# A change to a kernel

A Trainium2 kernel in Tile. Each change is traced through the code before it is run; then its result is given, and at the end why.

## The inputs

From the reference program:

~~~python
D_MODEL = 1024
BATCH = 1
SEQ = 1024
DEPTH = 1
CTX_LEN = 256
GRID_W = 64
N_MIXERS = 3
ALPHA = (2 * DEPTH) ** 0.25
BETA = (8 * DEPTH) ** -0.25
LN_EPS = 1e-6
RMS_EPS = 1e-6
N_MOD = 6
FFN_HIDDEN = -(-8 * D_MODEL // (3 * 256)) * 256
POOL_WINDOWS = (2, 4, 8, 16)
N_POOL_GROUPS = len(POOL_WINDOWS)
POOL_GROUP_DIM = D_MODEL // N_POOL_GROUPS
HGRN_HEAD_DIM = 128
HGRN_HEADS = D_MODEL // HGRN_HEAD_DIM
HGRN_CHUNK = 64
NA_HEAD_DIM = 64
NA_HEADS = D_MODEL // NA_HEAD_DIM
NA_ROWS = 8
NA_COLS = 16
NA_QBLOCK = 16
NA_KBAND = 32
N_POOL_LAYERS = len(range(0, DEPTH, N_MIXERS))
N_HGRN_LAYERS = len(range(1, DEPTH, N_MIXERS))
N_NA_LAYERS = len(range(2, DEPTH, N_MIXERS))
kernel_name = 'hybrid_pool_hgrn2_natten_dit_trunk'
_drawn_inputs = setup_inputs
def setup_inputs(seed: int = 0) -> dict:
    key = jax.random.key(seed)
    ks = jax.random.split(key, 20)
    D = D_MODEL
    F = FFN_HIDDEN
    GD = POOL_GROUP_DIM
    def nrm(k, shape, s):
        return jax.random.normal(k, shape, jnp.float32) * s
    return {
        'x': nrm(ks[0], (BATCH, SEQ, D), 1.0),
        'c': nrm(ks[1], (BATCH, D), 1.0),
        'ctx': nrm(ks[2], (BATCH, CTX_LEN, D), 1.0),
        'c_ctx': nrm(ks[3], (D,), 1.0),
        'mod_w': nrm(ks[4], (DEPTH, D, N_MOD * D), 0.5 * D ** -0.5),
        'mod_b': nrm(ks[5], (DEPTH, N_MOD * D), 0.02),
        'ln_g': 1.0 + nrm(ks[6], (DEPTH, 2, D), 0.02),
        'ln_b': nrm(ks[7], (DEPTH, 2, D), 0.02),
        'ffn_w_in': nrm(ks[8], (DEPTH, D, 2 * F), D ** -0.5),
        'ffn_w_out': nrm(ks[9], (DEPTH, F, D), BETA * F ** -0.5),
        'pool_w': nrm(ks[10], (N_POOL_LAYERS, N_POOL_GROUPS, GD, GD), BETA * GD ** -0.5),
        'pool_scale': 1.0 + nrm(ks[11], (N_POOL_LAYERS, D), 0.02),
        'hgrn_w_in': nrm(ks[12], (N_HGRN_LAYERS, D, 5 * D), D ** -0.5),
        'hgrn_lb_logits': 1.0 + nrm(ks[13], (2, DEPTH, D), 0.02),
        'hgrn_norm_w': 1.0 + nrm(ks[14], (N_HGRN_LAYERS, D), 0.02),
        'hgrn_w_out': nrm(ks[15], (N_HGRN_LAYERS, D, D), BETA * D ** -0.5),
        'na_w_qkv': nrm(ks[16], (N_NA_LAYERS, D, 3 * D), D ** -0.5),
        'na_rpb': nrm(ks[17], (N_NA_LAYERS, NA_HEADS, 2 * NA_ROWS - 1, 2 * NA_COLS - 1), 0.02),
        'na_w_out': nrm(ks[18], (N_NA_LAYERS, D, D), BETA * D ** -0.5),
    }
def setup_inputs(seed=0):
    import zlib
    import numpy as np
    out = dict(_drawn_inputs(seed))
    spreads = {}
    factors = {'mod_b': 4.471, 'pool_scale': 8.0}
    for name, (base, spread) in spreads.items():
        noise = np.random.default_rng([zlib.crc32(name.encode()), seed]).standard_normal(out[name].shape)
        drawn = base * np.exp(spread * noise) if base else spread * noise
        out[name] = __import__('jax').numpy.asarray(drawn.astype(out[name].dtype))
    for name, factor in factors.items():
        out[name] = (out[name] * factor).astype(out[name].dtype)
    return out
~~~

## The kernel

This version passes the check below. Lines that stand in the diff are not repeated here, as marked.

~~~python
from contextlib import ExitStack
import numpy as np
import concourse.bass as bass
import concourse.tile as tile
from concourse import mybir
from concourse._compat import with_exitstack
from concourse.masks import make_identity
F32 = mybir.dt.float32
F32R = mybir.dt.float32r
ACT = mybir.ActivationFunctionType
ALU = mybir.AluOpType
P = 128
D = 1024
T = 1024
F = 2816
KT = D // P
TT = T // P
NF = F // P
HALF = 512
# ... lines 20 to 31 stand in the diff
        m = np.zeros((T, T), np.float64)
        for i in t:
# ... lines 34 to 65 stand in the diff
        nc.tensor.matmul(ps, ll, rh, start=False, stop=last)
# ... lines 67 to 327 stand in the diff
    with tile.TileContext(nc) as tc:
        trunk_kernel(tc, *aps.values(), out)
    r = run_bass_kernel_spmd(nc, [{f"in_{k}": v for k, v in a.items()}], core_ids=[0])
    return r.results[0]["out_0"].reshape(1, T, D)
~~~

## The check

Each version is built for the chip and then run in the instruction-level simulator with its race detector on. The run must end, and the outputs must be finite and agree with the reference within bounds. A version can fail by a data race, a semaphore race, a deadlock, NaN or inf, wrong values, a read of memory that it has not written, or a refusal by the build. The simulator fills memory that was never written with NaN and refuses most reads of bytes that still belong to an earlier tile. Tile gives a tile its slot at its first write; tiles of one tag take their slots in the order in which the code first writes them, while other ready work may be reordered; a deadlock over slots is found when the kernel is built.

## Change 1, to the kernel above

~~~diff
--- before.py
+++ after.py
@@ -20,12 +20,16 @@
 ALPHA = 2.0**0.25
 LN_EPS = 1e-6
 WINDOWS = (2, 4, 8, 16)
-BAND = 144
+REACH = 8
+BAND = P + 2 * REACH
 SH1, SC1, G1, SH2, SC2, G2 = range(6)
-def pool_bands():
+ORDER = ((1, 2, 3, 4), (5, 6, 7, 0))
+N_CONST = 4 * BAND + 4 * 2 * REACH + 2 * 4
+def pool_constants():
     t = np.arange(T)
-    bands = np.zeros((P, 4, 3, BAND), np.float32)
-    sums = np.zeros((4, T), np.float32)
+    mid = np.zeros((P, 4, BAND), np.float32)
+    edge = np.zeros((P, 4, 2, REACH), np.float32)
+    sums = np.zeros((P, 2, 4), np.float32)
     for g, w in enumerate(WINDOWS):
         lo, hi = w // 2, w - 1 - w // 2
         start, end = np.clip(t - lo, 0, T), np.clip(t + hi + 1, 0, T)
@@ -34,32 +38,36 @@
             m[i, start[i] : end[i]] = 1.0 / (end[i] - start[i])
         m -= np.eye(T)
         m = m.astype(np.float32)
-        sums[g] = m.astype(np.float64).sum(1)
-        for kind, s in enumerate((0, 1, TT - 1)):
-            a, b = band_of(s)
-            bands[:, g, kind, : b - a] = m[a:b, s * P : (s + 1) * P].T
-    return bands, sums
-def band_of(s):
-    return max(0, s * P - 8), min(T, s * P + P + 8)
+        mid[:, g] = m[3 * P - REACH : 4 * P + REACH, 3 * P : 4 * P].T
+        edge[:, g, 0] = m[:REACH, :P].T
+        edge[:, g, 1] = m[T - REACH :, T - P :].T
+        s = m.astype(np.float64).sum(1)
+        sums[:, 0, g], sums[:, 1, g] = s[:P], s[T - P :]
+    return np.concatenate([q.reshape(P, -1) for q in (mid, edge, sums)], 1)
 @with_exitstack
 def trunk_kernel(ctx: ExitStack, tc: tile.TileContext, x, c, mod_w, mod_b, ln_g, ln_b, ffn_w_in, ffn_w_out,
-                 pool_w, pool_scale, bands, sums, out):
+                 pool_w, pool_scale, consts, out):
     nc = tc.nc
     keep = ctx.enter_context(tc.tile_pool(name="keep", bufs=1))
     ring = ctx.enter_context(tc.tile_pool(name="ring", bufs=1))
-    psum = ctx.enter_context(tc.tile_pool(name="psum", bufs=4, space=bass.MemoryType.PSUM))
-    def kb4(tag, name, bufs, dt=F32, shape=(P, 1024)):
+    psum = ctx.enter_context(tc.tile_pool(name="psum", bufs=8, space=bass.MemoryType.PSUM))
+    dram = ctx.enter_context(tc.tile_pool(name="dram", bufs=1, space=bass.MemoryType.DRAM))
+    def slot(tag, name, bufs, dt=F32, shape=(P, 1024)):
         return ring.tile(list(shape), dt, tag=tag, name=name, bufs=bufs)
     def stage(name, shape=(P, 1024)):
-        return kb4("stg", name, 4, F32, shape)
-    def row(name):
-        return kb4("row", name, 3)
-    def half_kb(name, dt=F32):
-        return ring.tile([P, HALF], dt, tag="tmp", name=name, bufs=4)
-    def bank_a(name):
-        return psum.tile([P, HALF], F32, tag="pa", name=name, bufs=4)
-    def bank_b(name):
-        return psum.tile([P, HALF], F32, tag="pb", name=name, bufs=4)
+        return slot("stg", name, 4, F32, shape)
+    def row(name, shape=(P, 1024)):
+        return slot("row", name, 3, F32, shape)
+    def half_row(name):
+        return slot("tmp", name, 4, F32, (P, HALF))
+    def wh_slot(name, dt=F32R, shape=(P, 4, 256)):
+        return slot("wh", name, 6, dt, shape)
+    def wl_slot(name, dt=F32R, shape=(P, 4, 256)):
+        return slot("wl", name, 6, dt, shape)
+    def bank(name):
+        return psum.tile([P, HALF], F32, tag="ps", name=name, bufs=8)
+    def small(name, shape, bufs=1, tag=None):
+        return keep.tile(list(shape), F32, tag=tag or name, name=name, bufs=bufs)
     def mm3(ps, lh, ll, rh, rl, first, last):
         nc.tensor.matmul(ps, lh, rh, start=first, stop=False)
         nc.tensor.matmul(ps, lh, rl, start=False, stop=False)
@@ -67,261 +75,406 @@
     def split(hi, lo, src):
         nc.scalar.copy(hi, src)
         nc.vector.tensor_tensor(lo, src, hi.bitcast(F32), ALU.subtract)
-    rows = keep.tile([72, P], F32, tag="rows", name="rows")
+    rows = small("rows", (72, P))
     nc.sync.dma_start(rows[0:8, :], c[0].rearrange("(j p) -> j p", p=P))
     nc.sync.dma_start(rows[8:56, :], mod_b.rearrange("(j p) -> j p", p=P))
     nc.sync.dma_start(rows[56:64, :], ln_g[0].rearrange("(j p) -> j p", p=P))
     nc.sync.dma_start(rows[64:72, :], ln_b[0].rearrange("(j p) -> j p", p=P))
-    xr = keep.tile([P, TT, D], F32, tag="xr", name="xr")
-    xv = x.rearrange("(i p) d -> p i d", p=P)
-    band = [kb4("al", f"band{j}", 3, F32, (P, 2, 3, BAND)) for j in range(2)]
-    for j in range(2):
-        nc.sync.dma_start(band[j], bands[:, 2 * j : 2 * j + 2])
-    for i in range(0, TT, 2):
-        nc.sync.dma_start(xr[:, i : i + 2, :], xv[:, i : i + 2, :])
-    ident = keep.tile([P, P], F32, tag="ident", name="ident")
+    cst = small("consts", (P, N_CONST))
+    nc.sync.dma_start(cst, consts)
+    mid = cst[:, : 4 * BAND].rearrange("p (g t) -> p g t", g=4)
+    edge = cst[:, 4 * BAND : 4 * BAND + 8 * REACH].rearrange("p (g e t) -> p g e t", g=4, e=2)
+    row_sum = cst[:, 4 * BAND + 8 * REACH :].rearrange("p (e g) -> p e g", e=2)
+    xr = [slot(f"xr{i}", f"x{i}", 1) for i in range(TT)]
+    for i in range(TT):
+        nc.sync.dma_start(xr[i], x[i * P : (i + 1) * P, :])
+    def pool_w_raw(tiles):
+        for j, w in enumerate(tiles):
+            nc.sync.dma_start(w, pool_w[2 * j : 2 * j + 2].rearrange("g (k p) d -> p (g k) d", p=P))
+        return tiles
+    wp = pool_w_raw([wh_slot("wp0", F32), wl_slot("wp1", F32)])
+    ident = small("ident", (P, P))
     make_identity(nc, ident)
-    ones = keep.tile([P, P], F32, tag="ones", name="ones")
+    ones = small("ones", (P, P))
     nc.gpsimd.memset(ones, 1.0)
-    eps = keep.tile([P, 1], F32, tag="eps", name="eps")
+    eps = small("eps", (P, 1))
     nc.gpsimd.memset(eps, LN_EPS)
-    cols = keep.tile([P, 72], F32, tag="cols", name="cols")
-    ps = bank_b("ps_cols")
+    cols = small("cols", (P, 72))
+    ps = bank("ps_cols")
     nc.tensor.transpose(ps[:, :72], rows, ident[:72, :72])
     nc.vector.tensor_copy(cols, ps[:, :72])
-    s_col = keep.tile([P, KT], F32, tag="s_col", name="s_col")
+    s_col = small("s_col", (P, KT))
     nc.scalar.activation(s_col, cols[:, 0:8], ACT.Silu)
-    hh = keep.tile([P, KT, T], F32R, tag="hh", name="pt_hi")
-    hl = keep.tile([P, KT, T], F32R, tag="hl", name="pt_lo")
-    def pool_transposed(ct, half):
-        g = ct // 2
-        ps = bank_a(f"ps_pt{ct}_{half}")
-        h0, h1 = half * HALF, (half + 1) * HALF
-        todo = [s for s in range(TT) if band_of(s)[0] < h1 and band_of(s)[1] > h0]
-        for n, s in enumerate(todo):
-            a, b = band_of(s)
-            lo, hi = max(a, h0), min(b, h1)
-            kind = 0 if s == 0 else 2 if s == TT - 1 else 1
-            nc.tensor.matmul(ps[:, lo - h0 : hi - h0], xr[:, s, ct * P : (ct + 1) * P],
-                             band[g // 2][:, g % 2, kind, lo - a : hi - a],
-                             start=n == 0, stop=n == len(todo) - 1, skip_group_check=True)
-        hi_ = hh[:, ct, h0:h1]
-        nc.scalar.copy(hi_, ps)
-        nc.vector.tensor_tensor(hl[:, ct, h0:h1], ps, hi_.bitcast(F32), ALU.subtract)
+    def half_pair(half, name, dt=F32R, shape=(P, KT, HALF)):
+        return [slot(f"h{q}{half}", f"{name}_{q}{half}", 1, dt, shape) for q in "hl"]
+    def pool_spans(half):
+        spans = []
+        pieces = ((P, 0), ) if half == 0 else ((5 * P, 0), (0, 3 * P))
+        for t0, c0 in pieces:
+            t1 = t0 + (HALF if half == 0 else 3 * P if c0 == 0 else P)
+            for s in range(TT):
+                a, b = max(s * P - REACH, REACH), min(s * P + P + REACH, T - REACH)
+                lo, hi = max(a, t0), min(b, t1)
+                if lo < hi:
+                    o = lo - (s * P - REACH)
+                    spans.append((s, c0 + lo - t0, c0 + hi - t0, lambda g, o=o, n=hi - lo: mid[:, g, o : o + n]))
+            if t0 == 0:
+                spans.append((0, c0, c0 + REACH, lambda g: edge[:, g, 0, :]))
+            if t1 == T:
+                spans.append((TT - 1, c0 + t1 - t0 - REACH, c0 + t1 - t0, lambda g: edge[:, g, 1, :]))
+        return spans
+    pt = [half_pair(half, "pt") for half in range(2)]
+    def pool_transposed(half, ct):
+        ps = bank(f"ps_pt{half}_{ct}")
+        spans = pool_spans(half)
+        for n, (s, a, b, rhs) in enumerate(spans):
+            nc.tensor.matmul(ps[:, a:b], xr[s][:, ct * P : (ct + 1) * P], rhs(ct // 2),
+                             start=n == 0, stop=n == len(spans) - 1, skip_group_check=True)
+        hi = pt[half][0][:, ct, :]
+        nc.scalar.copy(hi, ps)
+        nc.vector.tensor_tensor(pt[half][1][:, ct, :], ps, hi.bitcast(F32), ALU.subtract)
     for half in range(2):
         for ct in range(KT):
-            pool_transposed(ct, half)
-    def mod_sum(j):
+            pool_transposed(half, ct)
+    def mod_w_tile(j, k):
+        w = stage(f"mw{j}_{k}")
+        nc.sync.dma_start(w, mod_w[k * P : (k + 1) * P, j * D : (j + 1) * D])
+        return w
+    def accumulate(acc, w, k, first):
+        if first:
+            nc.vector.tensor_scalar(acc, w, s_col[:, k : k + 1], None, ALU.mult)
+        else:
+            nc.vector.scalar_tensor_tensor(acc, w, s_col[:, k : k + 1], acc, ALU.mult, ALU.add)
+    def mod_col(j, on_pe=()):
         acc = row(f"acc{j}")
+        ps = bank(f"ps_col{j}")
+        started = False
         for k in range(KT):
-            w = stage(f"mw{j}_{k}")
-            nc.sync.dma_start(w, mod_w[k * P : (k + 1) * P, j * D : (j + 1) * D])
-            if k == 0:
-                nc.vector.tensor_scalar(acc, w, s_col[:, 0:1], None, ALU.mult)
-            else:
-                nc.vector.scalar_tensor_tensor(acc, w, s_col[:, k : k + 1], acc, ALU.mult, ALU.add)
-        return acc
-    def mod_col(j, plus):
-        acc = mod_sum(j)
-        ps = bank_b(f"ps_col{j}")
+            w = mod_w_tile(j, k)
+            if k not in on_pe:
+                accumulate(acc, w, k, k == 0)
+                continue
+            for n in range(KT):
+                nc.tensor.matmul(ps[:, n : n + 1], w[:, n * P : (n + 1) * P], s_col[:, k : k + 1],
+                                 start=not started, stop=False, skip_group_check=True)
+                started = True
         for n in range(KT):
-            nc.tensor.matmul(ps[:, n : n + 1], acc[:, n * P : (n + 1) * P], ones[:, 0:1], start=True, stop=True)
-        col = keep.tile([P, KT], F32, tag=f"col{j}", name=f"col{j}")
-        nc.vector.scalar_tensor_tensor(col, ps[:, :KT], plus, cols[:, 8 + j * KT : 8 + (j + 1) * KT], ALU.add, ALU.add)
-        return col
+            nc.tensor.matmul(ps[:, n : n + 1], acc[:, n * P : (n + 1) * P], ones[:, 0:1],
+                             start=not started, stop=n == KT - 1, skip_group_check=True)
+            started = True
+        return ps[:, :KT]
     def mod_row(j):
-        acc = mod_sum(j)
-        nc.vector.tensor_tensor(acc[0:1, :], acc[0:1, :], seed_row(j), ALU.add)
+        acc = row(f"acc{j}")
+        seed = stage(f"seed{j}", (1, D))
+        nc.sync.dma_start(seed, mod_b[j * D : (j + 1) * D].rearrange("(o d) -> o d", o=1))
+        for k in range(KT):
+            accumulate(acc, mod_w_tile(j, k), k, k == 0)
+        nc.vector.tensor_tensor(acc[0:1, :], acc[0:1, :], seed, ALU.add)
         banks = []
         for h in range(2):
-            ps = bank_b(f"ps_row{j}_{h}")
+            ps = bank(f"ps_row{j}_{h}")
             nc.tensor.matmul(ps, ones, acc[:, h * HALF : (h + 1) * HALF], start=True, stop=True)
             banks.append(ps)
         return banks
-    def seed_row(j):
-        b = kb4("ol", f"seedrow{j}", 3, F32, (1, 1024))
-        nc.sync.dma_start(b, mod_b[j * D : (j + 1) * D].rearrange("(o d) -> o d", o=1))
-        return b
-    wp = [kb4("ah", f"wp{j}", 3, F32, (P, 4, 256)) for j in range(2)]
-    for j in range(2):
-        nc.sync.dma_start(wp[j], pool_w[2 * j : 2 * j + 2].rearrange("g (k p) d -> p (g k) d", p=P))
+    def bias_col(j):
+        return cols[:, 8 + j * KT : 8 + (j + 1) * KT]
+    sc1 = small("sc1", (P, KT))
+    nc.vector.scalar_tensor_tensor(sc1, mod_col(SC1, (5, 6, 7)), 1.0, bias_col(SC1), ALU.add, ALU.add)
+    wps = [[slot(f"wp{q}{j}", f"wps{q}{j}", 1, F32R, (P, 4, 256)) for j in range(2)] for q in "hl"]
+    for n in range(KT):
+        j, k = n // 4, n % 4
+        hi = wps[0][j][:, k, :]
+        nc.scalar.activation(hi, wp[j][:, k, :], ACT.Copy, scale=sc1[:, n : n + 1])
+        nc.vector.scalar_tensor_tensor(wps[1][j][:, k, :], wp[j][:, k, :], sc1[:, n : n + 1], hi.bitcast(F32),
+                                       ALU.mult, ALU.subtract)
+    def pooled(half, p):
+        banks = []
+        for h in range(2):
+            ps = bank(f"ps_ox{half}_{p}_{h}")
+            for g in (2 * h, 2 * h + 1):
+                dst = ps[:, (g % 2) * 256 : (g % 2 + 1) * 256]
+                for k in range(2):
+                    lh, ll = (q[:, 2 * g + k, p * P : (p + 1) * P] for q in pt[half])
+                    rh, rl = (q[h][:, 2 * (g % 2) + k, :] for q in wps)
+                    mm3(dst, lh, ll, rh, rl, k == 0, k == 1)
+            banks.append(ps)
+        return banks
+    def column_half(h):
+        return slice(h * HALF, (h + 1) * HALF)
+    ox = []
+    for p in range(4):
+        o = (wh_slot, wl_slot)[p % 2](f"ox{p}", F32, (P, 1024))
+        for h, ps in enumerate(pooled(0, p)):
+            nc.scalar.copy(o[:, column_half(h)], ps)
+        ox.append(o)
     psc = row("psc")
     nc.sync.dma_start(psc, pool_scale.partition_broadcast(P))
-    sums_sb = kb4("ol", "sums_sb", 3, F32, (1, 4, 2, P))
-    nc.sync.dma_start(sums_sb, sums)
-    sc1 = mod_col(SC1, 1.0)
-    wph = [kb4("ah", "wph0", 3, F32R, (P, 4, 256)), kb4("al", "wph1", 3, F32R, (P, 4, 256))]
-    wpl = [kb4("oh", "wpl0", 3, F32R, (P, 4, 256)), kb4("oh", "wpl1", 3, F32R, (P, 4, 256))]
-    sh1 = mod_col(SH1, 0.0)
-    vrow = kb4("ol", "vrow", 3, F32, (1, 1024))
-    for g in range(4):
-        ps = bank_b(f"ps_v{g}")
-        for k in range(2):
-            nc.tensor.matmul(ps[:1, :256], sh1[:, 2 * g + k : 2 * g + k + 1], wp[g // 2][:, 2 * (g % 2) + k, :],
-                             start=k == 0, stop=k == 1)
-        nc.vector.tensor_copy(vrow[:, g * 256 : (g + 1) * 256], ps[:1, :256])
-    for j in range(2):
-        for n in range(4):
-            w = wp[j][:, n, :]
-            nc.vector.tensor_scalar(w, w, sc1[:, 4 * j + n : 4 * j + n + 1], None, ALU.mult)
-        split(wph[j], wpl[j], wp[j])
-    pooled = []
-    for i in range(TT):
-        o = kb4(("wl", "wl", "wl", "wh", "wh", "wh", "al", "al")[i], f"ox{i}", 3)
-        for h in range(2):
-            ps = bank_a(f"ps_ox{i}_{h}")
-            for gg in range(2):
-                g = 2 * h + gg
-                dst = ps[:, gg * 256 : (gg + 1) * 256]
-                edge = i in (0, TT - 1)
-                for k in range(2):
-                    lh, ll = (q[:, 2 * g + k, i * P : (i + 1) * P] for q in (hh, hl))
-                    n = 2 * (g % 2) + k
-                    rh, rl = wph[g // 2][:, n, :], wpl[g // 2][:, n, :]
-                    mm3(dst, lh, ll, rh, rl, k == 0, k == 1 and not edge)
-                if edge:
-                    nc.tensor.matmul(dst, sums_sb[:, g, 0 if i == 0 else 1, :], vrow[:, g * 256 : (g + 1) * 256],
-                                     start=False, stop=True)
-            nc.scalar.copy(o[:, h * HALF : (h + 1) * HALF], ps)
-        pooled.append(o)
-    g1 = row("g1")
+    g1 = slot("g1", "g1", 1)
     for h, ps in enumerate(mod_row(G1)):
-        s = slice(h * HALF, (h + 1) * HALF)
-        nc.vector.tensor_tensor(g1[:, s], ps, psc[:, s], ALU.mult)
-    def layer_norm_stats(z, name):
-        st = keep.tile([P, 2, 6], F32, tag="st", name=f"st{name}", bufs=3)
-        for h in range(2):
-            nc.vector.bn_stats(st[:, h, :], z[:, h * HALF : (h + 1) * HALF])
-        mv = keep.tile([P, 4], F32, tag="mv", name=f"mv{name}", bufs=3)
-        nc.vector.bn_aggr(mv[:, 0:2], st)
+        nc.vector.tensor_tensor(g1[:, column_half(h)], ps, psc[:, column_half(h)], ALU.mult)
+    def rstd_of(mv):
         nc.scalar.activation(mv[:, 2:3], mv[:, 1:2], ACT.Sqrt, bias=eps[:, 0:1])
         nc.vector.reciprocal(mv[:, 3:4], mv[:, 2:3])
         return mv[:, 0:1], mv[:, 3:4]
-    for i in range(TT):
-        o = pooled[i]
-        z = xr[:, i, :]
-        nc.gpsimd.tensor_tensor(o, o, g1, ALU.mult)
+    xn_of = {}
+    def first_norm(i):
+        z = xr[i]
+        st = small(f"st{i}", (P, 2, 6), 3, "st")
+        for h in range(2):
+            nc.vector.bn_stats(st[:, h, :], z[:, column_half(h)])
+        mv = small(f"mv{i}", (P, 4), 3, "mv")
+        nc.vector.bn_aggr(mv[:, 0:2], st)
+        mu, rstd = rstd_of(mv)
+        nc.vector.tensor_scalar(z, z, mu, rstd, ALU.subtract, ALU.mult)
+        xn_of[i] = dram.tile([P, D], F32, tag=f"xn{i}", name=f"xn{i}", bufs=1)
+    def keep_rows(half):
+        for i in ORDER[half]:
+            nc.sync.dma_start(xn_of[i], xr[i])
+    gain = small("gain", (P, KT))
+    shift = small("shift", (P, KT))
+    def mod2_piece(q, on_pe):
+        ps = bank(f"ps_m2_{q}")
+        for n, j in enumerate((SC2, SH2)):
+            at = j * D + q * 256
+            tiles = []
+            for kh in range(2):
+                w = stage(f"m2_{j}_{q}_{kh}", (P, 4, 256))
+                nc.sync.dma_start(w, mod_w[kh * HALF : (kh + 1) * HALF, at : at + 256].rearrange(
+                    "(k p) n -> p k n", p=P))
+                tiles.append(w)
+            first = n == 0
+            if on_pe:
+                for k in range(KT):
+                    for m in range(2):
+                        nc.tensor.matmul(ps[:, 2 * n + m : 2 * n + m + 1],
+                                         tiles[k // 4][:, k % 4, m * P : (m + 1) * P], s_col[:, k : k + 1],
+                                         start=first and k == 0 and m == 0, stop=n == 1 and k == KT - 1 and m == 1,
+                                         skip_group_check=True)
+            else:
+                acc = small(f"acc2_{j}_{q}", (P, 256), 2, "acc2")
+                for k in range(KT):
+                    accumulate(acc, tiles[k // 4][:, k % 4, :], k, k == 0)
+                for m in range(2):
+                    nc.tensor.matmul(ps[:, 2 * n + m : 2 * n + m + 1], acc[:, m * P : (m + 1) * P], ones[:, 0:1],
+                                     start=first and m == 0, stop=n == 1 and m == 1, skip_group_check=True)
+        k2 = slice(2 * q, 2 * q + 2)
+        sc, sh = small(f"sc2_{q}", (P, 2), 2, "sc2"), shift[:, k2]
+        nc.vector.scalar_tensor_tensor(sc, ps[:, 0:2], 1.0, bias_col(SC2)[:, k2], ALU.add, ALU.add)
+        nc.vector.tensor_tensor(gain[:, k2], sc, cols[:, 56:64][:, k2], ALU.mult)
+        nc.vector.tensor_tensor(sh, sc, cols[:, 64:72][:, k2], ALU.mult)
+        nc.vector.tensor_tensor(sh, sh, ps[:, 2:4], ALU.add)
+        nc.vector.tensor_tensor(sh, sh, bias_col(SH2)[:, k2], ALU.add)
+    hT = [None, None]
+    def to_hidden_in(half, k):
+        ps = bank(f"ps_h{half}_{k}")
+        for n, i in enumerate(ORDER[half]):
+            nc.tensor.transpose(ps[:, n * P : (n + 1) * P], xr[i][:, k * P : (k + 1) * P], ident)
+        h32 = half_row(f"h32_{half}_{k}")
+        hi, lo = (q[:, k, :] for q in hT[half])
+        nc.scalar.activation(hi, ps, ACT.Identity, bias=shift[:, k : k + 1], scale=gain[:, k : k + 1])
+        nc.vector.tensor_scalar(h32, ps, gain[:, k : k + 1], shift[:, k : k + 1], ALU.mult, ALU.add)
+        nc.vector.tensor_tensor(lo, h32, hi.bitcast(F32), ALU.subtract)
+    def w_in(pair, kh):
+        tiles = []
+        for part in range(2):
+            at = part * F + pair * 256
+            w = stage(f"wi{pair}_{kh}_{part}", (P, 4, 256))
+            nc.sync.dma_start(w, ffn_w_in[kh * HALF : (kh + 1) * HALF, at : at + 256].rearrange(
+                "(k p) n -> p k n", p=P))
+            hi, lo = wh_slot(f"wih{pair}_{kh}_{part}"), wl_slot(f"wil{pair}_{kh}_{part}")
+            split(hi, lo, w)
+            tiles.append((hi, lo))
+        return tiles
+    a_of = {}
+    class Job:
+        def __init__(self, pair, half):
+            self.pair, self.half = pair, half
+            self.banks = {(part, m): bank(f"ps_u{pair}_{half}_{part}_{m}") for m in range(2) for part in range(2)}
+        def step(self, k, tiles):
+            rh, rl = (q[:, k, :] for q in hT[self.half])
+            for (part, m), ps in self.banks.items():
+                lh, ll = (q[:, k % 4, m * P : (m + 1) * P] for q in tiles[part])
+                mm3(ps, lh, ll, rh, rl, k == 0, k == KT - 1)
+        def finish(self):
+            for m in range(2):
+                f = 2 * self.pair + m
+                a = half_row(f"a{f}_{self.half}")
+                nc.scalar.activation(a, self.banks[0, m], ACT.Silu)
+                nc.vector.tensor_tensor(a, a, self.banks[1, m], ALU.mult)
+                d = dram.tile([P, HALF], F32, tag=f"a{f}_{self.half}", name=f"ad{f}_{self.half}", bufs=1)
+                nc.sync.dma_start(d, a)
+                a_of[f, self.half] = d
+    def whole_job(pair, half, w):
+        job = Job(pair, half)
+        for k in range(KT):
+            job.step(k, w[k // 4])
+        job.finish()
+    for p, i in enumerate(ORDER[0]):
+        o, z = ox[p], xr[i]
+        nc.vector.tensor_tensor(o, o, g1, ALU.mult)
         nc.vector.scalar_tensor_tensor(z, z, ALPHA, o, ALU.mult, ALU.add)
-        mu, rstd = layer_norm_stats(z, f"a{i}")
-        nc.vector.tensor_scalar(z, z, mu, rstd, ALU.subtract, ALU.mult)
-    sc2 = mod_col(SC2, 1.0)
-    sh2 = mod_col(SH2, 0.0)
-    gain = keep.tile([P, KT], F32, tag="gain", name="gain")
-    shift = keep.tile([P, KT], F32, tag="shift", name="shift")
-    nc.vector.tensor_tensor(gain, sc2, cols[:, 56:64], ALU.mult)
-    nc.vector.tensor_tensor(shift, sc2, cols[:, 64:72], ALU.mult)
-    nc.vector.tensor_tensor(shift, shift, sh2, ALU.add)
-    hh = keep.tile([P, KT, T], F32R, tag="hh", name="h_hi")
-    hl = keep.tile([P, KT, T], F32R, tag="hl", name="h_lo")
+        first_norm(i)
+    mod2_piece(0, True)
+    hT[0] = half_pair(0, "h")
+    w0 = [w_in(0, 0)]
+    job = Job(0, 0)
+    for q in range(4):
+        if q + 1 < 4:
+            mod2_piece(q + 1, False)
+        if q == 1:
+            w0.append(w_in(0, 1))
+        for k in (2 * q, 2 * q + 1):
+            to_hidden_in(0, k)
+        for k in (2 * q, 2 * q + 1):
+            job.step(k, w0[k // 4])
+    job.finish()
+    w1 = [w_in(1, kh) for kh in range(2)]
+    whole_job(1, 0, w1)
+    def second_half_rows(p, bent):
+        i = ORDER[1][p]
+        z = xr[i]
+        for h, ps in enumerate(pooled(1, p)):
+            o, s = half_row(f"o{i}_{h}"), column_half(h)
+            if bent is None:
+                nc.vector.tensor_tensor(o, ps, g1[:, s], ALU.mult)
+            else:
+                for g in range(2):
+                    s2 = slice(g * 256, (g + 1) * 256)
+                    nc.vector.scalar_tensor_tensor(o[:, s2], bent[:, h * HALF + g * 256 : h * HALF + (g + 1) * 256],
+                                                   row_sum[:, 1 if i else 0, 2 * h + g : 2 * h + g + 1], ps[:, s2],
+                                                   ALU.mult, ALU.add)
+                nc.vector.tensor_tensor(o, o, g1[:, s], ALU.mult)
+            nc.vector.scalar_tensor_tensor(z[:, s], z[:, s], ALPHA, o, ALU.mult, ALU.add)
+        first_norm(i)
+    for p in range(2):
+        second_half_rows(p, None)
+    sh1 = small("sh1", (P, KT))
+    nc.vector.tensor_tensor(sh1, mod_col(SH1), bias_col(SH1), ALU.add)
+    wp = pool_w_raw([stage(f"wpr{j}", (P, 4, 256)) for j in range(2)])
+    acc = row("acc_v")
+    for n in range(KT):
+        dst = acc[:, (n // 2) * 256 : (n // 2 + 1) * 256]
+        if n % 2 == 0:
+            nc.vector.tensor_scalar(dst, wp[n // 4][:, n % 4, :], sh1[:, n : n + 1], None, ALU.mult)
+        else:
+            nc.vector.scalar_tensor_tensor(dst, wp[n // 4][:, n % 4, :], sh1[:, n : n + 1], dst, ALU.mult, ALU.add)
+    bent = row("bent")
+    for h in range(2):
+        ps = bank(f"ps_v{h}")
+        nc.tensor.matmul(ps, ones, acc[:, column_half(h)], start=True, stop=True)
+        nc.scalar.copy(bent[:, column_half(h)], ps)
+    for p in range(2, 4):
+        second_half_rows(p, bent)
+    hT[1] = half_pair(1, "h")
+    for k in range(KT):
+        to_hidden_in(1, k)
+    whole_job(1, 1, w1)
     for half in range(2):
-        for k in range(KT):
-            ps = bank_b(f"ps_h{half}_{k}")
-            for n in range(4):
-                nc.tensor.transpose(ps[:, n * P : (n + 1) * P], xr[:, 4 * half + n, k * P : (k + 1) * P], ident)
-            h32 = half_kb(f"h32_{half}_{k}")
-            s = slice(half * HALF, (half + 1) * HALF)
-            nc.scalar.activation(h32, ps, ACT.Identity, bias=shift[:, k : k + 1], scale=gain[:, k : k + 1])
-            split(hh[:, k, s], hl[:, k, s], h32)
-    def ln_row(name, src):
-        r = row(name)
+        keep_rows(half)
+    whole_job(0, 1, [w_in(0, kh) for kh in range(2)])
+    for pair in range(2, NF // 2):
+        w = [w_in(pair, kh) for kh in range(2)]
+        for half in range(2):
+            whole_job(pair, half, w)
+    PLACES = [("xr0", "xr1"), ("xr2", "xr3"), ("xr4", "xr5"), ("xr6", "xr7"), ("wph0", "wpl0"), ("wph1", "wpl1"),
+              "h0", "h0", "h0", "h0", "h1", "h1", "h1", "h1",
+              ("xr0", "xr1"), ("xr2", "xr3"), ("xr4", "xr5"), ("xr6", "xr7"), ("wph0", "wpl0"), ("wph1", "wpl1"),
+              "h0", "h0"]
+    RELOADED = ["h1", "h1", "h1", "h1", ("xr0", "xr1"), ("xr2", "xr3"), ("xr4", "xr5"), ("xr6", "xr7"),
+                ("wph0", "wpl0"), ("wph1", "wpl1")]
+    block = {}
+    def w_out(f, place, again=""):
+        w = stage(f"wo{f}{again}")
+        nc.sync.dma_start(w, ffn_w_out[f * P : (f + 1) * P, :])
+        if isinstance(place, str):
+            at, tiles = block.get(place, (4, None))
+            if at == 4:
+                at, tiles = 0, half_pair(int(place[1]), f"wo{f}{again}", F32R, (P, 4, 1024))
+            block[place] = (at + 1, tiles)
+            hi, lo = (q[:, at, :] for q in tiles)
+        else:
+            hi, lo = (slot(tag, f"wo{f}{again}_{tag}", 1, F32R) for tag in place)
+        split(hi, lo, w)
+        return hi, lo
+    def hidden(f, half):
+        src = half_row(f"ar{f}_{half}")
+        nc.sync.dma_start(src, a_of[f, half])
+        a = wl_slot(f"as{f}_{half}", F32R, (P, 2, HALF))
+        split(a[:, 0, :], a[:, 1, :], src)
+        return a
+    def out_steps(banks, f_list, a, w, first, last):
+        for b, ps in enumerate(banks):
+            t, s = slice((b // 2) * P, (b // 2 + 1) * P), column_half(b % 2)
+            for f in f_list:
+                hi, lo = w[f]
+                mm3(ps, a[f][:, 0, t], a[f][:, 1, t], hi[:, s], lo[:, s], first and f == f_list[0],
+                    last and f == f_list[-1])
+            if last:
+                yield b, ps
+    def bring_row(name, src):
+        r = wh_slot(name, F32, (P, 1024))
         nc.sync.dma_start(r, src.partition_broadcast(P))
         return r
-    def w_in_half(f, part):
-        w = stage(f"wi{f}_{part}", (P, KT, P))
-        at = part * F + f * P
-        nc.sync.dma_start(w, ffn_w_in[:, at : at + P].rearrange("(k p) n -> p k n", p=P))
-        wh = kb4("wh", f"wih{f}_{part}", 3, F32R, (P, KT, P))
-        wl = kb4("wl", f"wil{f}_{part}", 3, F32R, (P, KT, P))
-        split(wh, wl, w)
-        return wh, wl
-    w_next = [w_in_half(0, 0), w_in_half(0, 1)]
-    acc = mod_row(G2)
-    g2 = row("g2")
-    for h, ps in enumerate(acc):
-        nc.vector.tensor_copy(g2[:, h * HALF : (h + 1) * HALF], ps)
-    lg, lb = ln_row("ln1g", ln_g[0]), ln_row("ln1b", ln_b[0])
-    def residual(i):
-        z = xr[:, i, :]
-        nc.vector.scalar_tensor_tensor(z, z, ALPHA, lg, ALU.mult, ALU.mult)
-        nc.vector.scalar_tensor_tensor(z, lb, ALPHA, z, ALU.mult, ALU.add)
-    def hidden(f, ws):
-        gate, up = [], []
-        for banks, (wh, wl) in ((gate, ws[0]), (up, ws[1])):
-            for half in range(2):
-                ps = bank_a(f"ps_u{f}_{len(gate)}_{len(up)}")
-                s = slice(half * HALF, (half + 1) * HALF)
-                for k in range(KT):
-                    mm3(ps, wh[:, k, :], wl[:, k, :], hh[:, k, s], hl[:, k, s], k == 0, k == KT - 1)
-                banks.append(ps)
-        ah = kb4("ah", f"ah{f}", 3, F32R)
-        al = kb4("al", f"al{f}", 3, F32R)
-        for half in range(2):
-            s = slice(half * HALF, (half + 1) * HALF)
-            sg = half_kb(f"sg{f}_{half}")
-            nc.scalar.activation(sg, gate[half], ACT.Silu)
-            nc.vector.tensor_tensor(sg, sg, up[half], ALU.mult)
-            split(ah[:, s], al[:, s], sg)
-        return ah, al
-    def w_out_rows(f):
-        w = stage(f"wo{f}")
-        nc.sync.dma_start(w, ffn_w_out[f * P : (f + 1) * P, :])
-        nc.vector.tensor_tensor(w, w, g2, ALU.mult)
-        oh = kb4("oh", f"oh{f}", 3, F32R)
-        ol = kb4("ol", f"ol{f}", 3, F32R)
-        split(oh, ol, w)
-        return oh, ol
-    def out_tile(i, group, emit):
-        for h in range(2):
-            ps = bank_b(f"ps_y{i}_{h}_{len(group)}")
-            s = slice(h * HALF, (h + 1) * HALF)
-            t = slice(i * P, (i + 1) * P)
-            for n, ((ah, al), (oh, ol)) in enumerate(group):
-                mm3(ps, ah[:, t], al[:, t], oh[:, s], ol[:, s], n == 0, n == len(group) - 1)
-            emit(i, s, ps)
-    def add_into(i, s, ps):
-        nc.vector.tensor_tensor(xr[:, i, s], xr[:, i, s], ps, ALU.add)
-    groups = [(2 * j, 2 * j + 1) for j in range(NF // 2)]
-    a_of, w_of = {}, {}
-    norm2 = None
-    done = 0
-    for f in range(NF):
-        ws = w_next
-        if f + 1 < NF:
-            w_next = [w_in_half(f + 1, 0), w_in_half(f + 1, 1)]
-        a_of[f] = hidden(f, ws)
-        w_of[f] = w_out_rows(f)
-        if f == 0:
-            for i in range(TT):
-                residual(i)
-        ready = f == NF - 1
-        while done < len(groups) and (groups[done][1] < f or ready):
-            if done == len(groups) - 1:
-                break
-            group = [(a_of.pop(n), w_of.pop(n)) for n in groups[done]]
-            for i in range(TT):
-                out_tile(i, group, add_into)
-            done += 1
-    group = [(a_of.pop(n), w_of.pop(n)) for n in groups[-1]]
-    lg, lb = ln_row("ln2g", ln_g[1]), ln_row("ln2b", ln_b[1])
-    for i in range(TT):
-        out_tile(i, group, add_into)
-        z = xr[:, i, :]
-        mu, rstd = layer_norm_stats(z, f"b{i}")
-        nc.vector.tensor_scalar(z, z, mu, rstd, ALU.subtract, ALU.mult)
-        nc.vector.tensor_tensor(z, z, lg, ALU.mult)
-        nc.vector.tensor_tensor(z, z, lb, ALU.add)
-        nc.sync.dma_start(out[i * P : (i + 1) * P, :], z)
+    w_of = {}
+    g2 = lg1 = lb1 = lg2 = lb2 = None
+    def residual(half):
+        res = []
+        for i in ORDER[half]:
+            z = row(f"res{i}")
+            nc.sync.dma_start(z, xn_of[i])
+            nc.vector.scalar_tensor_tensor(z, z, ALPHA, lg1, ALU.mult, ALU.mult)
+            nc.vector.scalar_tensor_tensor(z, lb1, ALPHA, z, ALU.mult, ALU.add)
+            res.append(z)
+        return res
+    for half in range(2):
+        order = list(range(NF)) if half == 0 else list(range(10, NF)) + list(range(10))
+        head, tail = 2, 5 if half else 4
+        cuts = [order[:head]] + [[f] for f in order[head : NF - tail]] + [order[NF - tail :]]
+        banks = [bank(f"ps_y{half}_{b}") for b in range(8)]
+        a = {}
+        res = None
+        for n, f_list in enumerate(cuts):
+            for f in f_list:
+                if half == 0:
+                    w_of[f] = w_out(f, PLACES[f])
+                elif f < 10:
+                    w_of[f] = w_out(f, RELOADED[f], "r")
+                a[f] = hidden(f, half)
+            if half == 0 and n == 6:
+                acc = mod_row(G2)
+                g2 = wh_slot("g2", F32, (P, 1024))
+                for h, ps in enumerate(acc):
+                    nc.vector.tensor_copy(g2[:, column_half(h)], ps)
+                lg1, lb1 = bring_row("lg1", ln_g[0]), bring_row("lb1", ln_b[0])
+                lg2, lb2 = bring_row("lg2", ln_g[1]), bring_row("lb2", ln_b[1])
+            if n == len(cuts) - 4:
+                res = residual(half)
+            for b, ps in out_steps(banks, f_list, a, w_of, n == 0, n == len(cuts) - 1):
+                p, h = b // 2, b % 2
+                i, z, s = ORDER[half][p], res[p], column_half(h)
+                y = half_row(f"y{i}_{h}")
+                nc.vector.tensor_tensor(y, ps, g2[:, s], ALU.mult)
+                nc.vector.tensor_tensor(z[:, s], z[:, s], y, ALU.add)
+                if h == 0:
+                    st = small(f"su{i}", (P, 2, 6), 3, "st")
+                nc.vector.bn_stats(st[:, h, :], z[:, s])
+                if h == 1:
+                    mv = small(f"mw{i}", (P, 4), 3, "mv")
+                    nc.vector.bn_aggr(mv[:, 0:2], st)
+                    mu, rstd = rstd_of(mv)
+                    for s in (column_half(0), column_half(1)):
+                        nc.vector.scalar_tensor_tensor(z[:, s], z[:, s], mu, lg2[:, s], ALU.subtract, ALU.mult)
+                        nc.vector.scalar_tensor_tensor(z[:, s], z[:, s], rstd, lb2[:, s], ALU.mult, ALU.add)
+                        nc.sync.dma_start(out[i * P : (i + 1) * P, s], z[:, s])
 def kernel(**inputs):
     import concourse.bacc as bacc
     from concourse.bass_utils import run_bass_kernel_spmd
     nc = bacc.Bacc("TRN2", target_bir_lowering=False, num_devices=1)
-    bands, sums = pool_bands()
     a = {k: np.ascontiguousarray(inputs[k]) for k in
          ("x", "c", "mod_w", "mod_b", "ln_g", "ln_b", "ffn_w_in", "ffn_w_out", "pool_w", "pool_scale")}
     for k in ("x", "mod_w", "mod_b", "ln_g", "ln_b", "ffn_w_in", "ffn_w_out", "pool_w", "pool_scale"):
         a[k] = a[k][0]
-    a["bands"] = bands
-    a["sums"] = np.ascontiguousarray(np.stack([sums[:, :P], sums[:, T - P :]], 1)[None])
+    a["consts"] = pool_constants()
     aps = {k: nc.dram_tensor(f"in_{k}", v.shape, mybir.dt.from_np(v.dtype), kind="ExternalInput").ap()
            for k, v in a.items()}
     out = nc.dram_tensor("out_0", (T, D), F32, kind="ExternalOutput").ap()
~~~

### Trace

1. The diff, in order.
- Constants: `BAND` is 144 from `REACH`, and `ORDER` and `N_CONST` are new. `pool_constants` packs mid bands, edge bands and row sums.
- Pools: `psum` now has one tag `ps` with 8 bufs, and a DRAM pool is added. Ring tags are `stg` 4, `row` 3, `tmp` 4, `wh` 6, `wl` 6.
- Loads: `cst` is one tile, x becomes tags `xr0..xr7`, and pool_w goes to `wh`/`wl`.
- Pooling: transposed in halves through `pool_spans` into `hh0/hl0/hh1/hl1`.
- Modulation: `mod_col` partly on TensorE, `mod_row` takes two `ps` banks, `mod2_piece` takes one bank per quarter.
- Scaled pool weights `wph*`/`wpl*`, `pooled`, and `g1` under its own tag.
- Feed-forward: `Job` with four banks, and the hidden activations go to DRAM.
- Second-half rows, `bent`, `keep_rows`.
- Output phase: `PLACES`, `RELOADED`, eight `ps_y` banks per half, `mod_row(G2)` at trip 6, residual, norm and stores.
- Host: `consts` replaces `bands` and `sums`.

2. Constants. N_CONST = 4·144 + 4·16 + 8 = 648 floats. The parts are mid 576, edge 64, sums 8. The views start at 0, 576 and 640, matching the concatenation order. `row_sum` is read with e = 0 for tile 0 and e = 1 for tile 7, and the host stores `s[:P]` and `s[T-P:]`. These agree.

3. Does `pool_spans` cover each bank column?
- Half 0: t 128..640. s=0 gives 128..136 (columns 0..8), s=1 gives 128..264, s=4 gives 504..640. This is complete.
- Half 1, first piece 640..1024: s=4 gives 640..648, s=7 gives 888..1016 (columns 248..376), and the edge gives columns 376..384.
- Half 1, second piece 0..128: columns 384..512, where s=0 gives t 8..128, s=1 gives 120..128, and the edge gives 384..392.
- Overlaps accumulate with one start per bank. The PSUM page of the Trainium skill says a matmul without `first_mm` overwrites where the bit is clear and adds where it is set, which is what this needs.
- Is the mid band valid at t=8 and t=1015? For w=16 the windows are 0..16 and 1007..1023, both full. Closed.

4. Space in bytes.
- Ring: xr 32 KiB, wh 24, wl 24, stg 16, row 12, tmp 8, four h tags at 8·512·4 = 16 KiB making 64, the wp tags 16, g1 4. The total is 200 KiB = 204800.
- Keep: rows 512, consts 2592, ident 512, ones 512, eps 32, cols 288, s_col 32, sc1 32, st 3·64 = 192, mv 96, gain and shift 64, acc2 2048, sc2 64, sh1 32. The total is 7008.
- The sum is 211808 against about 208 KiB, the usable size in the Trainium skill's SBUF page. It fits with about 1,000 bytes left. The space suspicion closes.

5. First-half slots.
- `wp0`, `ox0`, `ox2` take three `wh` slots, and `wp1`, `ox1`, `ox3` take three `wl`. `w_in(0, 0)` adds two of each, making five of six. `w_in(0, 1)` comes after the `ox` reads and can reuse their slots.
- `w1` holds four of each until `whole_job(1, 1)`. The other users at that time are jobs whose weights are already read.
- In the first job four `ps` banks are held. `mod2_piece` and the transposes take and release the other four. No cycle is visible.

6. `mod_col(SC1, (5, 6, 7))`. k=0..4 go into `acc`. The first PE matmul at k=5, n=0 has start, and the later ones and the closing `ones` product accumulate into written columns. `mod2_piece` likewise has one start, at n=0, k=0, m=0. The second group's columns 2 and 3 find clear bits. Values are right.

7. Weight storage in the output phase. `"h0"` serves f=6..9, then at reaches 4 and a new pair serves 20, 21. `"h1"` serves 10..13, then the reloaded 0..3 in half 1, whose order begins with 10. `xr0/xr1` hold f=0, then f=14, then reloaded f=4 after 14 has been read in half 1. `xr` rows were saved by `keep_rows` first. Each replacement has its reader earlier in the order.

8. The eight output banks. The line is `banks = [bank(f"ps_y{half}_{b}") for b in range(8)]`, and the tag has `bufs=8`. A slot is taken at the first write.
- Half 0: head is 2 and tail 4, so `cuts[0]` = [0, 1], then [2] .. [17], then [18..21], 18 cuts in all.
- Trip n=0: `for b, ps in enumerate(banks)` in `out_steps` issues matmuls into all eight. The `if last: yield` does not stop the loop, because last is false; the generator runs through. All eight slots of `ps` are now taken.
- Trips 1..5 accumulate into the same tiles. The last accessors of `ps_y0_*` are the `y` products at n=17, so none is released before that.

9. Trip n=6 of half 0. `acc = mod_row(G2)` runs `ps = bank(f"ps_row{j}_{h}")` and `nc.tensor.matmul(ps, ones, ...)` for h=0 and h=1. These are the ninth and tenth `ps` tiles live together. Could a slot be free? The pool has eight bufs under the only tag, PSUM has eight banks, and all eight hold open accumulations.

10. Can reordering help? `ps_row` is written after the `ps_y0` tiles in code, and first writes in one tag keep code order, so it cannot take a slot ahead of them. Its slot must come from a `ps_y0` release. That release waits for `nc.vector.tensor_tensor(y, ps, g2[:, s], ALU.mult)`, the reader of the bank. `g2` is filled by `nc.vector.tensor_copy(g2[:, column_half(h)], ps)` from the `ps_row` banks. The chain closes: `ps_row` slot → release of `ps_y0` → `y` product → `g2` → `ps_row` matmul. No other ready work breaks it.

11. Remaining places. `residual` makes four `row` tiles against three bufs; the fourth can wait until the first row's final store, which does not itself need the fourth, so this only delays. In half 1 the head and tail are 2 and 5, no `mod_row` is called, and eight banks suffice. `wh` holds g2, lg1, lb1, lg2, lb2, five of six. GpSimd touches no PSUM in the new code.

12. Weighing. Addresses, values and space hold in the printed lines, the space narrowly. The cycle of step 10 is present on every schedule, as it depends only on the tag's eight slots, the code order of the tag's first writes and the data dependence through `g2`. The forecast is that the build finds a deadlock over PSUM slots at `ps_row` of G2 before anything runs.

Verdict before the run: it deadlocks (chance of passing: 3 in 100).

### Result

The version deadlocked.

~~~text
DeadlockException: Deadlock detected!
Tile res3_4381 (needed by I-4382, InstDMACopy from kernel.py::424) is waiting for a slot of tag 'row' of pool 'ring' (bufs=3); all of that tag's slots are held by acc5_4060, res1_4373, res2_4377.
Tile wo0r_h1_5055 (needed by I-5057, InstTensorCopy from kernel.py::76) is waiting for a slot of tag 'hh1' of pool 'ring' (bufs=1); all of that tag's slots are held by wo10_h1_4195.
Tile ps_row5_0_4088 (needed by I-4089, InstMatmult from kernel.py::176) is waiting for a slot of tag 'ps' of pool 'psum' (bufs=8); all of that tag's slots are held by ps_y0_0_3798, ps_y0_1_3799, ps_y0_2_3800, ps_y0_3_3801, ps_y0_4_3802, ps_y0_5_3803, ps_y0_6_3804, ps_y0_7_3805.
Tile wo4r_5203 (needed by I-5204, InstDMACopy from kernel.py::388) is waiting for a slot of tag 'stg' of pool 'ring' (bufs=4); all of that tag's slots are held by wo0r_5053, wo1r_5088, wo2r_5121, wo3r_5170.
If the tiles on a line above must be live at the same time, raise bufs= for their tag or give some of them another tag.
  line 481, in kernel: with tile.TileContext(nc) as tc:
~~~

## Trying a fix

Steps 8 to 10 found this fault. The message's `ps_row5_0_4088` waits on tag `ps` (bufs=8), held by `ps_y0_0_3798` to `ps_y0_7_3805`. A repair must fill `g2` before those banks open, since PSUM has no ninth bank; splitting the tag adds none.

~~~diff
--- before.py
+++ after.py
@@ -431,4 +431,9 @@
         head, tail = 2, 5 if half else 4
         cuts = [order[:head]] + [[f] for f in order[head : NF - tail]] + [order[NF - tail :]]
+        if half == 0:
+            acc = mod_row(G2)
+            g2 = wh_slot("g2", F32, (P, 1024))
+            for h, ps in enumerate(acc):
+                nc.vector.tensor_copy(g2[:, column_half(h)], ps)
         banks = [bank(f"ps_y{half}_{b}") for b in range(8)]
         a = {}
@@ -442,8 +447,4 @@
                 a[f] = hidden(f, half)
             if half == 0 and n == 6:
-                acc = mod_row(G2)
-                g2 = wh_slot("g2", F32, (P, 1024))
-                for h, ps in enumerate(acc):
-                    nc.vector.tensor_copy(g2[:, column_half(h)], ps)
                 lg1, lb1 = bring_row("lg1", ln_g[0]), bring_row("lb1", ln_b[0])
                 lg2, lb2 = bring_row("lg2", ln_g[1]), bring_row("lb2", ln_b[1])
~~~

Both `ps_row5` banks are now written before any `ps_y0` bank and released by the copies into `g2`, so all eight slots return. `acc5` also leaves `row`; the fourth residual row then waits only for the first row's stores. `wh` still holds five of six, and no bytes are added. The `hh1` and `stg` waits follow from the stalled banks. The remaining risk is a value error or race that the failed build hid. Chance of passing: 86 in 100.

The patched version passed the check.

The run confirms that the build orders this version and that the simulated outputs agree; it was not run on a chip. The patch cures the fault by computing `g2` ahead of the `ps_y0` banks, and keeps all eight. It gives up the overlap of the G2 sums with the first output trips, and holds one `wh` slot longer. A place ahead of the last pairs would likely serve too: with `g2` in `wh`, five slots stay for the four that the `w_in` calls of one pair take. The note before the run that a repair must fill `g2` before those banks open is too strict. A repair could also hold fewer `ps_y0` banks open, or copy one or more of them to SBUF without `g2` and multiply afterwards; neither was run.

## Why change 1 failed

A tile beyond its tag's count can be written only once an earlier holder is released, so a value that the release needs must not pass through the waiting tile. The rule comes from the code and the check's slot rules.

Before the change, `mod_row(G2)` ran ahead of the feed-forward loop, `w_out_rows` had already multiplied `g2` into the weights, and `add_into` drained each output bank after its group.

On a chip. The build stops while the instructions are being ordered, so no program exists and nothing reaches a chip.

The trace in hindsight. The forecast of a deadlock was right, for the right cause; steps 8 to 10 decide it and hold. Step 6 is loose on one point: at k=5 the matmuls for n=1 to 7 find clear bits and overwrite, and only the later products add into written columns; the sums it expects are the same. Step 3 does not list s=5 in half 0, which adds t 632..640 and leaves the coverage as stated. The recounts agree: 18 cuts, 648 constants, 204800 + 7008 = 211808 bytes with about 1,000 left.

Step 11 is incomplete: it counts four residual rows against three `row` slots but leaves out `acc5`, which the PSUM cycle held under the same tag. The patched version still keeps all four rows in `row`, and its pass bears out that the fourth only waits. The pass also settles, for the check, the values and the constants that the stopped build left open.

To carry over. When a change keeps as many tiles live as their tag has slots, in PSUM or in SBUF, list every further tile of that tag that the code writes before their last uses, and check whether every release that could free a slot for it needs a value computed through that tile.
